# A change to a kernel

A Trainium2 kernel in raw Bass. Each change is traced through the code before it is run; then its result is given, and at the end why.

## The inputs

From the reference program:

~~~python
D_MODEL = 1024
BATCH = 1
SEQ = 512
DEPTH = 1
MEM_LEN = 256
SSD_HEADS = 16
SSD_HEAD_DIM = 64
SSD_INNER = SSD_HEADS * SSD_HEAD_DIM
SSD_GROUPS = 2
SSD_HEADS_PER_GROUP = SSD_HEADS // SSD_GROUPS
SSD_STATE = 128
SSD_CONV = 4
SSD_CONV_DIM = SSD_INNER + 2 * SSD_GROUPS * SSD_STATE
SSD_CHUNK = 128
RET_HEADS = 8
RET_QK_DIM = 64
RET_V_DIM = 128
RET_QK = RET_HEADS * RET_QK_DIM
RET_INNER = RET_HEADS * RET_V_DIM
RET_CHUNK = 128
ROPE_BASE = 10000.0
MIX_WIDTH = SSD_INNER + RET_INNER
IN_SIZES = (SSD_INNER, SSD_CONV_DIM, SSD_HEADS, RET_QK, RET_QK, RET_INNER, RET_INNER)
IN_COLS = SSD_INNER + SSD_CONV_DIM + SSD_HEADS + 2 * RET_QK + 2 * RET_INNER
XATTN_HEADS = 4
XATTN_HEAD_DIM = D_MODEL // XATTN_HEADS
D_FF = 2752
FFN_CONV = 3
ALPHA = (2.0 * DEPTH) ** 0.25
BETA = (8.0 * DEPTH) ** -0.25
EPS = 1e-5
_first_inputs = first_inputs
_narrow_inputs = first_inputs
D_CONV = D_MODEL
CONV_GROUPS = 8
CONV_WIDTH = 3
D_RNN = (5 * D_MODEL) // 4
RNN_BLOCKS = 10
def setup_inputs(seed=0):
    out = dict(first_inputs(seed))
    for name, value in second_inputs(seed + 1).items():
        if name != "x":
            out[name + "_2"] = value
    for name, value in third_inputs(seed + 2).items():
        if name != "x":
            out[name + "_3"] = value
    return out
def setup_inputs(seed=0):
    import zlib
    import numpy as np
    out = dict(_drawn_inputs(seed))
    spreads = {}
    factors = {'rnn_conv_b_2': 3.107, 'b_rg_2': 5.971, 'b_ig_2': 3.321, 'ml_conv_b_3': 5.966}
    for name, (base, spread) in spreads.items():
        noise = np.random.default_rng([zlib.crc32(name.encode()), seed]).standard_normal(out[name].shape)
        drawn = base * np.exp(spread * noise) if base else spread * noise
        out[name] = jnp.asarray(drawn.astype(out[name].dtype))
    for name, factor in factors.items():
        out[name] = (out[name] * factor).astype(out[name].dtype)
    return out
~~~

## The kernel

This version passes the check below. Parts that the changes do not touch are left out, as marked.

~~~python
from contextlib import contextmanager
import numpy as np
import concourse.bass as bass
import concourse.mybir as mybir
F32 = mybir.dt.float32
F32R = mybir.dt.float32r
U32 = mybir.dt.uint32
ACT = mybir.ActivationFunctionType
ALU = mybir.AluOpType
AX = mybir.AxisListType
P = 128
T = 512
TT = T // P
D = 1024
DT = D // P
# ... lines 16 to 19 left out
SSD_HEADS, SSD_HD, SSD_CONV = 16, 64, 4
RET_HEADS, RET_QK, RET_DV = 8, 64, 128
# ... lines 22 to 26 left out
PEER_H, PEER_K = 8, 16
NKEYS = 128
SLOTS = PEER_H * PEER_K
ROWS = 8
NSA_H, NSA_DH, N_CMP, CMP_BLOCK, CMP_STRIDE = 8, 64, 31, 32, 16
FF3_TILES = 32
NEG = -1e30
SEG = [0, 512, 896, 1152]
SEG_LEN = 1280
# ... lines 36 to 56 left out
    a, par, at = {}, [], {}
    def param(name, v):
        at[name] = (sum(p.shape[1] for p in par), v.shape[1])
# ... lines 60 to 167 left out
    eye = np.eye(P)
# ... lines 169 to 176 left out
    eps = np.tile(np.array([[1e-5, 1e-6]]), (P, 1))
# ... lines 178 to 193 left out
    center = n * CMP_STRIDE + (CMP_BLOCK - 1) * 0.5
# ... lines 195 to 202 left out
    def __init__(self, nc, name):
        self.sem, self.base = nc.alloc_semaphore(name), 0
    def at(self, n):
        return self.base + n
    def passed(self, n):
        self.base += n
class Span:
    def __init__(self, counter, n):
        self.sem, self.base = counter.sem, counter.base
        counter.passed(n)
    def at(self, n):
        return self.base + n
class Chain:
    def __init__(self, eng, counter):
        self.eng, self.counter, self.turn = eng, counter, 0
# ... lines 218 to 247 left out
    def __init__(self, src, tiles, hi, lo):
        self.src, self.tiles, self.hi, self.lo, self.made = src, tiles, hi, lo, False
def part(name, act, evac, tile=P, n=T, tokens=0, by="act", steps=0, block_diag=False, side=None, side_steps=0, side_after=None, written_out=False, pe_before=None, sync_before=None, evac_before=None, after=None, made_by=None, act_at=None, seam=None, low_by="pool", more_room=None, limit=None):
    p = Names()
    p.after, p.made_by, p.act_at, p.seam, p.low_by, p.more_room = after, made_by, act_at or {}, seam, low_by, more_room
# ... lines 253 to 255 left out
    p.name, p.act, p.evac, p.tile, p.n, p.tokens, p.by, p.steps, p.block_diag = name, act, evac, tile, n, tokens, by, steps, block_diag
# ... lines 257 to 268 left out
        p.first = s.first_slab[p.index]
# ... lines 270 to 321 left out
        unit, before, raw, hi, lo = raw_and_split(p, i, j, u, c)
# ... lines 323 to 331 left out
        unit, before, raw, hi, lo = raw_and_split(p, i, j, u, c)
# ... lines 333 to 523 left out
    for p, split, at in fresh:
# ... lines 525 to 527 left out
    def __init__(self, quanta, share, pe, act, dve, sync=None, act_end=None, lead=0, pool=None):
        self.quanta, self.share, self.pe, self.act, self.dve, self.sync, self.act_end = quanta, share, pe, act, dve, sync, act_end
        self.pool = pool
        self.lead = lead
# ... lines 532 to 546 left out
        p.first, p.slabs = s.first_slab[p.index], s.first_slab[p.index + 1] - s.first_slab[p.index]
# ... lines 548 to 559 left out
    bank = lambda n: s.ps[n % 2]
# ... lines 561 to 666 left out
def linears_in_a_row(s, parts, dve_end=None, pe_end=None, act_end=None, ending=None, sync_end=None, in_front=None):
    ahead, s.ahead = s.ahead, 0
    tiles, units, rounds, last_unit, nth, rounded = [], [], [], [], [], 0
    unit0, split0, taken = s.units, s.split_units, {"dve": s.tiles, "act": s.act_tiles}
# ... lines 671 to 675 left out
        p.first, p.slabs = s.first_slab[p.index], s.first_slab[p.index + 1] - s.first_slab[p.index]
        pieces = -(-p.kt // UNIT_K)
        p.chunks = [(c * p.kt // pieces, (c + 1) * p.kt // pieces) for c in range(pieces)]
        p.start, p.fresh, p.first_taken = len(tiles), bool(p.split) and not p.split.made, taken[p.by]
# ... lines 680 to 708 left out
    bank = lambda n: s.ps[n % BANKS]
# ... lines 710 to 738 left out
        choice = usual + ([p.more_room] if p.more_room else [])
        in_use = [last_in.get(id(x[0]), -1 if x in usual else [k for k, u in enumerate(units) if u[0] is p][0] - 1) for x in choice]
        at = in_use.index(min(in_use))
# ... lines 742 to 744 left out
    on_dve = [m for m in range(ahead, len(units)) if units[m][0].split and units[m][0].low_by == "dve"]
# ... lines 746 to 751 left out
        before = [k for k in range(m) if units[k][0].split]
# ... lines 753 to 756 left out
    with s.nc.Block() as block:
# ... lines 758 to 829 left out
        def _(act):
# ... lines 831 to 876 left out
            running = [(seam.on_act(act, first_weights(seam)), seam, p, last, start) for seam, p, last, start in seams]
# ... lines 878 to 942 left out
                    low(pool, m)
# ... lines 944 to 959 stand in the diff
            dve.wait_ge(made[0].sem, made[1] + t + 1)
            if t >= 2:
                dve.wait_ge(self.added.sem, self.added.at(t - 1))
            dve.tensor_tensor(self.total if t == DT - 1 else self.running, self.src[:, 0, :] if t == 1 else self.running, self.src[:, t, :], ALU.add).then_inc(self.added.sem, 1)
    def means(self, pe):
        pe.wait_ge(self.added.sem, self.added.at(DT - 1))
        pe.matmul(self.s.ps[6][:], self.s.ones, self.total, start=True, stop=True).then_inc(self.mean.sem, 1)
# ... lines 967 to 970 left out
    def square(self, act, t, there):
        act.wait_ge(there[0].sem, there[1])
        if t >= 2:
            act.wait_ge(self.used.sem, self.used.at(max(t - 2, 1) if self.sums_on_dve or self.most_on_dve else t - 1))
        act.activation(self.slots[t % 2], self.src[:, t, :], ACT.Square).then_inc(self.squared.sem, 1)
    def add_square(self, dve, t):
        if t:
            dve.wait_ge(self.squared.sem, self.squared.at(t + 1))
            if t >= 2:
                dve.wait_ge(self.used.sem, self.used.at(t - 1))
            dve.tensor_tensor(self.total if t == DT - 1 else self.running, self.slots[0] if t == 1 else self.running, self.slots[t % 2], ALU.add).then_inc(self.used.sem, 1)
# ... lines 982 to 986 left out
    def columns_of_early_squares(self, pe):
        pe.wait_ge(self.used.sem, self.used.at(DT - 2))
        self.columns(pe, self.total, True, False).then_inc(self.used.sem, 1)
    def columns_of_last_square(self, pe):
        pe.wait_ge(self.squared.sem, self.squared.at(DT))
        self.columns(pe, self.slots[(DT - 1) % 2], False, True).then_inc(self.used.sem, 1)
    def share_squares(self):
        self.squared, self.squared_too = (Span(self.s.row_norm_sems[k], n) for k, n in (("squared", -4), ("squared_too", 4)))
# ... lines 995 to 1023 left out
    def ready_for_root(self, act):
        act.activation(self.s.small[:, 212:213], self.s.eps[self.eps], ACT.Sqrt)
    def take_root(self, act):
# ... lines 1027 to 1034 left out
    def turn_over(self, dve):
# ... lines 1036 to 1041 left out
    def spreads(self, pe):
        pe.wait_ge(self.root.sem, self.root.at(2))
        for j in range(TT):
            mm = pe.matmul(self.s.ps[6][:, j * P:(j + 1) * P], self.col[:, j:j + 1].broadcast_to([P, P]), self.s.eye, start=True, stop=True)
        mm.then_inc(self.spread.sem, 1)
    def scale(self, dve, t, tokens=T):
        if t == 0:
            dve.wait_ge(self.spread.sem, self.spread.at(1))
# ... lines 1050 to 1064 stand in the diff
        self.split, self.made, self.round0 = split, (self.s.evac_done, made), round0
    def warm(self, pe, count):
# ... lines 1067 to 1084 stand in the diff
            self.warm(pe, 4)
            yield
        if x.sums_on_dve:
# ... lines 1088 to 1105 left out
    def spread(self, pe, x):
# ... lines 1107 to 1130 left out
    def keep_behind(self, act, k):
        if self.keep:
            act.wait_ge(self.s.act_lo.sem, self.s.act_lo.at(self.round0 + k + 1))
            self.last.shift(act, k)
    def on_act(self, act, first_weights):
# ... lines 1136 to 1142 stand in the diff
        x.take_root(act)
        yield
        if y:
            for t in range(DT):
                act.wait_ge(x.scaled.sem, x.scaled.at(t + 1))
# ... lines 1148 to 1153 left out
        first_weights()
        for k in range(DT if self.split else 0):
            self.high(act, k)
# ... lines 1157 to 1170 stand in the diff
                if t % 2 == 0 and t:
                    y.square_on_dve(dve, t - 1, (x.kept, x.kept.at(t)))
            y.square_on_dve(dve, DT - 1, (x.kept, x.kept.at(DT)))
            y.turn_over(dve)
# ... lines 1175 to 1180 left out
class WithoutRoot(Seam):
    def __init__(self, s, behind, norm, later, gain_shift, shift_ready, squares):
        Seam.__init__(self, s, behind, norm)
        self.later, self.gain_shift, self.shift_ready, self.squares = later, gain_shift, shift_ready, squares
    def high(self, act, k):
        x = self.first
        act.wait_ge(x.scaled.sem, x.scaled.at(k + 1))
        act.activation(self.split.hi(k), x.dst[:, k, :], ACT.Identity, bias=self.gain_shift[:, k:k + 1], scale=self.later.gain[:, k:k + 1]).then_inc(self.s.act_hi.sem, 1)
    def low(self, dve, k):
        x = self.first
        dve.wait_ge(self.s.act_hi.sem, self.s.act_hi.at(self.round0 + k + 1))
        dve.wait_ge(x.kept.sem, x.kept.at(k + 1))
        dve.scalar_tensor_tensor(self.split.lo(k), x.dst[:, k, :], self.later.gain[:, k:k + 1], self.split.hi(k).bitcast(F32), ALU.mult, ALU.subtract).then_inc(self.s.act_lo.sem, 1)
    def on_act(self, act, first_weights):
# ... lines 1195 to 1203 stand in the diff
        act.wait_ge(self.shift_ready.sem, self.shift_ready.at(1))
# ... lines 1205 to 1212 left out
    def add_squares(self, dve):
        y, total = self.later, self.squares[:, 0, :]
# ... lines 1215 to 1219 left out
class RootBeside(Seam):
    def __init__(self, s, behind, norm, total):
        Seam.__init__(self, s, behind, norm)
        self.total = total
    def add_made(self, dve, t):
        for k in {2: (0, 1), 3: (2, 3), 4: (4, 5), 5: (6, 7), 6: ()}.get(t, ()):
            self.first.scale(dve, k)
        for k in {3: (0, 1), 4: (2, 3), 5: (4, 5), 6: (6, 7)}.get(t, ()):
            self.low(dve, k)
    def square_made(self, act, t):
        if t == 2:
            self.first.take_root(act)
        for k in {3: (0, 1), 4: (2, 3), 5: (4, 5), 6: (6, 7)}.get(t, ()):
            self.high(act, k)
    def sum_up(self, pe, t):
        x = self.first
        if t == 1:
            pe.wait_ge(x.used.sem, x.used.at(DT - 1))
            x.columns(pe, self.total, True, True).then_inc(x.used.sem, 1)
# ... lines 1239 to 1244 stand in the diff
        yield
    def on_dve(self, dve):
        pass
class NormTwice(Seam):
    def __init__(self, s, dst, eps, gain, gain2, bias2, squares, rows, there):
        self.s, self.behind, self.src, self.dst, self.eps, self.gain, self.gain2, self.bias, self.slots = s, None, s.x, dst, eps, gain, gain2, bias2, squares
        self.third_unit, self.there = None, there
        self.pe_plan = self.act_plan = ()
        col = lambda at, n: s.small[:, at:at + n]
        self.inverse, self.both = col(208, TT), col(212, TT)
        self.weights, self.gains = col(216, 2 * DT).rearrange("p (k n) -> p k n", n=2), col(232, DT)
        sems = s.row_norm_sems
        self.weighed, self.squared, self.used, self.turned, self.root, self.spread, self.scaled, self.kept = (
            Span(sems[k], n) for k, n in (("added", 3), ("squared", 16), ("used", 16), ("turned", 4), ("root", 14), ("spread", 4), ("scaled", 8), ("kept", 8)))
        self.tiles = (range(TT - 1), range(TT - 1, TT))
        self.tokens_of = (slice(0, T - P), slice(T - P, T))
        self.rows = [rows[0:2, x] for x in self.tokens_of]
        self.row_sums = [s.ps[b][0:2, x] for b, x in zip((4, 7), self.tokens_of)]
        self.sums = [s.ps[b][:, 0:2 * TT].rearrange("p (j n) -> p j n", n=2) for b in (5, 2)]
        self.last = self
    def warm(self, pe, count):
        for _ in range(count):
            pe.matmul(self.s.ps[7][:, 0:P], self.s.ones, self.s.ones, start=True, stop=True)
    def sum_up(self, pe, t):
        pass
    def square(self, act, n, t):
        if n == 0 and t >= 2:
            act.wait_ge(self.used.sem, self.used.at(t - 1))
        act.activation(self.square_at(n, t), self.src[:, t, self.tokens_of[n]], ACT.Square).then_inc(self.squared.sem, 1)
# ... lines 1274 to 1276 left out
        k, at = divmod(t * P, T)
# ... lines 1278 to 1287 left out
        for at, j in enumerate(self.tiles[n]):
# ... lines 1289 to 1295 left out
    def second_power(self, dve, n):
        inverse, both, sums = self.of_tiles(n, self.inverse), self.of_tiles(n, self.both), self.of_tiles(n, self.sums[n])
# ... lines 1298 to 1304 left out
        both = self.of_tiles(n, self.both)
        act.wait_ge(self.root.sem, self.root.at(7 * n + 4))
        act.activation(both, both, ACT.Sqrt, bias=self.s.eps[self.eps], scale=1.0 / D).then_inc(self.root.sem, 1)
    def factors(self, dve, n):
        inverse, both = self.of_tiles(n, self.inverse), self.of_tiles(n, self.both)
# ... lines 1310 to 1313 left out
    def spreads(self, pe, n):
        pe.wait_ge(self.root.sem, self.root.at(7 * n + 7))
        for bank, col in ((4, self.both), (5, self.inverse)):
            for j in self.tiles[n]:
                mm = pe.matmul(self.s.ps[bank][:, j * P:(j + 1) * P], col[:, j:j + 1].broadcast_to([P, P]), self.s.eye, start=True, stop=True)
            mm.then_inc(self.spread.sem, 1)
    def scale(self, dve, n, t):
        x = self.tokens_of[n]
        return dve.scalar_tensor_tensor(self.dst[:, t, x], self.src[:, t, x], self.gains[:, t:t + 1], self.s.ps[4][:, x], ALU.mult, ALU.mult)
# ... lines 1323 to 1408 left out
def residual(s, scale=1.0):
# ... lines 1410 to 1412 left out
def store(dst, func=ACT.Copy, bias=None, scale=1.0):
# ... lines 1414 to 1416 left out
        return act.activation(dst(t), ps, func, bias=bias(t), scale=scale)
    return evac
def store_by_token(dst, tiles, width=256):
# ... lines 1420 to 1425 left out
    for dst, src in ((s.par[:], s.I["params"]), (s.xflat[:, 0:half], s.I["x"][:, 0:half])):
# ... lines 1427 to 1502 left out
    def warm(pe):
        pe.wait_ge(s.tables_loaded.sem, s.tables_loaded.at(16))
        for _ in range(16):
            pe.matmul(s.ps[7][:, 0:P], s.ones, s.ones, start=True, stop=True)
# ... lines 1507 to 1523 left out
        row = lambda k: s.arena[0:SSD_HEADS, k * T:(k + 1) * T]
# ... lines 1525 to 1537 left out
        act.activation(self.e, self.e, ACT.Exp, scale=-1.0).then_inc(s.rows_exp.sem, 1)
# ... lines 1539 to 1569 left out
        for k, src in enumerate((self.dt, self.acs)):
# ... lines 1571 to 1601 left out
        seg, ps = self.cb[:, g, SEG[a]:SEG[a] + seg_width(a)], s.ps[6 + n % 2]
# ... lines 1603 to 1629 left out
        first = att[:, 0:2 * T].rearrange("p (b t) -> p b t", b=2)[:, :, 0:P]
# ... lines 1631 to 1732 left out
    def __init__(self, s, decay, att):
        self.s, self.decay, self.att = s, decay, att
        self.s_ready, self.s_done, self.y_ready, self.y_done = s.beside_sems[0:4]
        self.results = s.qk.rearrange("p (e j) t -> p j e t", e=2)
# ... lines 1737 to 1776 left out
    pair = lambda o: s.arena[:, o * T:o * T + 2 * SEG_LEN].rearrange("p (e n) -> p e n", e=2)
# ... lines 1778 to 1786 left out
    def variances(pe, g):
        for u in range(4):
            pe.wait_ge(sq_ready.sem, sq_ready.at(4 * g + u + 1))
            mm = pe.matmul(s.ps[6 + g][:], s.ones, sq[:, u, :], start=u == 0, stop=u == 3)
        mm.then_inc(var_ready.sem, 1)
# ... lines 1792 to 1862 left out
    mean_ready, cen_ready, sq_ready, var_ready, std_ready, spread, applied, high_ready = s.beside_sems[0:8]
# ... lines 1864 to 1939 left out
    mixed.made = True
# ... lines 1941 to 1960 left out
    squares = [s.arena[:, k * T:(k + 1) * T] for k in (30, 31)]
# ... lines 1962 to 1979 left out
    u.q, u.k, u.keys, u.table, u.slope, u.ok, u.scale = q, k, keys, table, slope, ok, scale
    u.v, u.pieces, u.channels, u.row, u.causal = v, pieces, channels, row, causal
    return u
AHEAD = 2
PROBS = 4
def attention(s, units, attended):
    nc = s.nc
    sc_ready, shifted, exp_ready, p_ready, pt_ready, pt_done = s.norm_sems
# ... lines 1988 to 2111 left out
    attended.made = True
# ... lines 2113 to 2125 left out
ADA_GROUP = 6
def modulation(s):
    rows = s.arena[:, 44 * T:44 * T + 2 * ADA_GROUP * D].rearrange("p (j d) -> p j d", d=D)
# ... lines 2129 to 2142 left out
    def modulate(dve, step, group, only=None):
# ... lines 2144 to 2159 left out
def conv_glu(s):
# ... lines 2161 to 2186 left out
        src, dst = up[:, t % 2, :], acc[:, t % 2, :]
# ... lines 2188 to 2225 left out
        load_rows(sync, group)
# ... lines 2227 to 2241 stand in the diff
        part("w_down", Split(lambda k: gated[:, k, :], FF_TILES, s.rounded(22), s.rounded(0)), residual(s, ALPHA), by="dve", sync_before=rows_behind,
             evac_before=modulate_before, act_at={2: silu_row}, made_by=lambda k: (min(2 * k + 2, UP_TILES - 1), gated_ready, gated_ready.at(k + 1))),
# ... lines 2244 to 2250 stand in the diff
    s.gates_ready.passed(2 * DT)
# ... lines 2252 to 2269 left out
def build(nc, I, at, out, upto=99):
    s = Names()
    s.nc, s.I, s.next_part, s.tiles, s.units, s.split_units, s.ahead, s.slab_end, s.first_slab = nc, I, 0, 0, 0, 0, 0, [], [0]
# ... lines 2273 to 2281 left out
    s.small = nc.alloc_sbuf_tensor("small", [P, 256], F32)
# ... lines 2283 to 2285 left out
    s.arena = nc.alloc_sbuf_tensor("arena", [P, 74 * T], F32)
# ... lines 2287 to 2289 left out
    s.banks = nc.alloc_psum_tensor("bank", [P, 8 * T], F32)[:]
    s.ps = [s.banks[:, b * T:(b + 1) * T] for b in range(8)]
    s.eye, s.turn, s.causal, s.ones = (s.base[:, k * P:(k + 1) * P] for k in range(4))
    s.pick = s.base[:, 4 * P + 2:]
    s.eps = [s.base[:, 4 * P + k:4 * P + k + 1] for k in range(2)]
    s.col = lambda name: s.par[:, at[name][0]:at[name][0] + at[name][1]]
# ... lines 2296 to 2304 left out
    s.row_norm_sems = {k: Counter(nc, "row_norm_" + k) for k in ("added", "mean", "centred", "squared", "squared_too", "used", "summed", "root", "turned", "spread", "scaled", "kept")}
    s.ada_ready = [Counter(nc, f"ada_ready{k}") for k in range(2)]
    s.ada_silu, s.ada_used = Counter(nc, "ada_silu"), Counter(nc, "ada_used")
    s.banked, s.evacuated, s.used_pe, s.diag_ready, s.gate_final, s.combined, s.turned, s.iota_loaded, s.tokens_ready, s.tile_added = (
# ... lines 2309 to 2315 stand in the diff
    s.spatial_sems = [Counter(nc, "spatial_" + n) for n in ("mean", "centred", "squared", "var", "root", "scaled", "shifted", "turned", "taken", "masked", "mixed", "used")]
    s.memory_sems = [Counter(nc, "memory_" + n) for n in ("cols", "max", "diff", "exp", "bound", "floor", "scores", "att", "sums", "abs", "done")]
    s.heads_sems = [Counter(nc, "heads_" + n) for n in ("mean", "centred", "squared", "var", "root", "rows", "spread")]
    s.cmp_sems = [Counter(nc, "cmp_" + n) for n in ("summed", "hidden", "second", "copied")]
# ... lines 2320 to 2326 left out
def second_inputs(s, taken0, made0, convolved0, gains, beside_ax):
# ... lines 2328 to 2332 left out
    ready, taken = s.pair_sems
# ... lines 2334 to 2371 left out
        dst, src = s.rc[:, t, :], lambda k: s.rx[:, t, k:k + T]
# ... lines 2373 to 2401 left out
    square = [s.arena[:, o * T:(o + 1) * T] for o in (34, 65)]
# ... lines 2403 to 2496 left out
GROUPS = TT * PEER_H
FIRST_HEADS = 2
PIECES = 12
# ... lines 2500 to 2508 left out
def products_by(i):
    return min(2 * DT * PEER_H, 2 * DT * FIRST_HEADS + 2 + 2 * min(i + 1, DT - 1) + max(i + 2 - DT, 0))
# ... lines 2511 to 2518 stand in the diff
        self.indf = f(64, 32).rearrange("p (two k) -> p two k", two=2)
        self.top = [f(96 + PEER_K * k, PEER_K) for k in range(2)]
        self.pos = f(128, PEER_K).bitcast(U32)
        self.posf, self.row, self.column, self.number, self.second_number, self.iota = [f(144 + PEER_K * k, PEER_K) for k in range(6)]
        self.totals, self.biggest = [f(240 + k, 1) for k in range(2)], f(242, 1)
# ... lines 2524 to 2556 left out
        dve.tensor_copy(self.s.expert[:, c * PEER_K:(c + 1) * PEER_K], self.number).then_inc(self.chosen.sem, 1)
# ... lines 2558 to 2564 stand in the diff
        if n < 4:
            half, second = divmod(n, 2)
# ... lines 2567 to 2587 left out
    def weights(self, dve, step, c):
        total = self.totals[c % 2]
# ... lines 2590 to 2596 left out
class InFront:
    def __init__(self, on_sync, on_pe, on_act, on_pool, on_dve, passed):
        self.on_sync, self.on_pe, self.on_act, self.on_pool, self.on_dve, self.passed = on_sync, on_pe, on_act, on_pool, on_dve, passed
def experts(s, n, norms):
    v = s.view
    q, y = v(8, 16), s.arena[:, 62 * T:64 * T]
    keys = s.arena[:, 24 * T:28 * T].rearrange("p (c n) -> p c n", n=NKEYS)
# ... lines 2604 to 2611 stand in the diff
    assert index == s.next_part and not s.ahead
# ... lines 2613 to 2619 left out
    tokens = lambda a: s.banks[:, 4 * T:6 * T] if a % 2 == 0 else s.banks[:, 0:2 * T]
    total = s.banks[:, 6 * T:8 * T]
    last = GROUPS * PEER_K - 1
# ... lines 2623 to 2642 left out
    def on_pe(pe):
        def weights(t, k):
            w = place(t // 2).rearrange("p (k n) -> p k n", k=kt)
            return w[:, k, t % 2 * P:(t % 2 + 1) * P]
        def wait_for_weights(t):
# ... lines 2648 to 2660 stand in the diff
                begin = first_columns(t)
                if k == 0:
                    if t < 2:
                        pe.wait_ge(first_taken.sem, first_taken.at(2 * FIRST_HEADS - 1 + t))
# ... lines 2665 to 2690 left out
        def add(i):
# ... lines 2692 to 2696 left out
            for half in range(2):
                mm = pe.matmul(total[:, half * T:(half + 1) * T], diag[:, j, :], rows[:, j, D + half * T:D + (half + 1) * T],
# ... lines 2699 to 2712 stand in the diff
                add(i)
            products(range(made, products_by(i)))
            made = products_by(i)
# ... lines 2716 to 2730 left out
    def on_act(act):
        step = Chain(act, s.act_chain)
        def take_first(t):
            act.wait_ge(first_made.sem, first_made.at(t + 1))
            act.activation(q[:, t, 0:P], s.ps[t % 2][:, 0:P], ACT.Copy).then_inc(first_taken.sem, 1)
# ... lines 2736 to 2739 left out
        def weigh(i):
            at = slice(i, i + 1)
            act.wait_ge(s.dotted.sem, s.dotted.at(i + 1))
            step(act.activation(dots[:, at], dots[:, at], ACT.Gelu_apprx_tanh))
            act.activation(weight[:, at], dots[:, at], ACT.Copy, scale=s.gate[:, at]).then_inc(s.weighed.sem, 1)
        def diagonal(i):
# ... lines 2746 to 2752 stand in the diff
            choice.exp(act, c)
            take(2 * c + 1)
        for i in range(last + 1):
# ... lines 2756 to 2782 left out
    def on_dve(dve):
        step = Chain(dve, s.dve_chain)
        def dot(i):
            j = i % ROWS
# ... lines 2787 to 2794 stand in the diff
            if times == 1:
                ins = dve.tensor_scalar(y, row, weight[:, i:i + 1], None, ALU.mult)
            else:
                dve.wait_ge(s.added.sem, s.added.at(times - 1))
                ins = dve.scalar_tensor_tensor(y, row, weight[:, i:i + 1], y, ALU.mult, ALU.add)
            ins.then_inc(s.added.sem, 1)
        def combine(a):
# ... lines 2802 to 2804 left out
            else:
                dve.wait_ge(s.added.sem, s.added.at(rows_by_vector(SLOTS - 1)))
                ins = dve.tensor_tensor(y, y, total, ALU.add)
            ins.then_inc(combined.sem, 1)
        def add_tile(a):
# ... lines 2810 to 2820 stand in the diff
        for i in range(last + 1):
# ... lines 2822 to 2838 left out
    def passed():
        choice.passed()
# ... lines 2841 to 2847 stand in the diff
        for c in (used_pe, s.diag_ready):
            c.passed(rows_by_tensor(last))
        for c in (s.dotted, s.weighed):
# ... lines 2851 to 2859 left out
def third_projection(s):
    v = s.view
    s.h = v(0, 8)
    squares = [s.arena[:, k * T:(k + 1) * T] for k in (72, 73)]
# ... lines 2864 to 2869 left out
    small = 17 * T + 64
# ... lines 2871 to 2904 left out
    def make_blocks(pool):
        pool.wait_ge(s.act_taken.sem, kvc_done)
        pool.wait_ge(s.lo_made.sem, s.split_units)
        for k, pe_name in enumerate(("pe_k", "pe_v")):
            tokens = s.kvc[:, k, :].rearrange("p (m l) -> p l m", l=CMP_STRIDE)
# ... lines 2910 to 2969 left out
    def __init__(self, s, squares, root, by_token, tmp, w, b):
        self.s, self.squares, self.root, self.by_token, self.tmp, self.w, self.b = s, squares, root, by_token, tmp, w, b
        (self.mean_ready, self.centred, self.squared, self.var_ready, self.root_ready, self.scaled, self.shifted, self.turned, self.taken,
         self.masked, self.mixed, self.used) = s.spatial_sems
# ... lines 2974 to 2987 left out
    def square(self, act):
        for u in range(4):
            act.wait_ge(self.centred.sem, self.centred.at(u + 1))
            act.activation(self.squares[:, u, :], self.s.gv[:, u, :], ACT.Square).then_inc(self.squared.sem, 1)
# ... lines 2992 to 2996 left out
    def take_root(self, act):
        act.wait_ge(self.var_ready.sem, self.var_ready.at(1))
        act.activation(self.root, self.s.ps[7][:], ACT.Sqrt, bias=self.s.eps[1], scale=1.0 / (4 * P)).then_inc(self.root_ready.sem, 1)
# ... lines 3000 to 3046 left out
    def __init__(self, s, att, floor, rec):
        self.s, self.att, self.floor, self.rec = s, att, floor, rec
        self.g_col = s.small[:, 128:144].rearrange("p (a h) -> p a h", a=TT)
        (self.cols_ready, self.max_ready, self.diff_ready, self.exp_ready, self.bound_ready, self.floor_ready, self.s_ready, self.att_ready,
         self.sums_ready, self.abs_ready, self.done) = s.memory_sems
# ... lines 3052 to 3133 left out
    def __init__(self, s, squares, root):
        self.s, self.squares, self.root = s, squares, root
        self.mean_ready, self.centred, self.squared, self.var_ready, self.root_ready, self.rows_ready, self.spread_ready = s.heads_sems
# ... lines 3137 to 3146 left out
    def square(self, act):
        for g in range(4):
            act.wait_ge(self.centred.sem, self.centred.at(g + 1))
            act.activation(self.squares[:, g, :], self.s.yb[:, g, :], ACT.Square).then_inc(self.squared.sem, 1)
# ... lines 3151 to 3156 left out
    def take_root(self, act):
        s = self.s
        act.wait_ge(self.var_ready.sem, self.var_ready.at(1))
        act.activation(self.root, s.ps[6][0:4, :], ACT.Sqrt, bias=s.eps[1][0:4, :], scale=1.0 / P).then_inc(self.root_ready.sem, 1)
    def turn_over(self, dve):
        dve.wait_ge(self.root_ready.sem, self.root_ready.at(1))
        dve.reciprocal(self.root, self.root).then_inc(self.rows_ready.sem, 1)
    def spread(self, pe):
        s = self.s
        pe.wait_ge(self.rows_ready.sem, self.rows_ready.at(1))
        for g in range(4):
            pe.matmul(s.ps[2 + g][:], s.eye[0:4, g:g + 1].broadcast_to([4, P]), self.root, start=True, stop=True).then_inc(self.spread_ready.sem, 1)
# ... lines 3169 to 3291 left out
    def __init__(self, s, banks):
        self.s, self.banks = s, banks
        self.phi1 = [x.rearrange("p (i e) -> p i e", i=CMP_BLOCK) for x in s.phi1]
        self.summed, self.hidden_ready, self.second_ready, self.copied = s.cmp_sems
# ... lines 3296 to 3328 left out
class SparseAttention:
    SETS = 4
# ... lines 3331 to 3622 left out
~~~

## The check

Each version is built for the chip and then run in the instruction-level simulator with its race detector on. The run must end, and the outputs must be finite and agree with the reference within bounds. A version can fail by a data race, a semaphore race, a deadlock, NaN or inf, wrong values, a read of memory that it has not written, or a refusal by the build. The simulator fills memory that was never written with NaN and refuses most reads of bytes that still belong to an earlier tile.

## Change 1, to the kernel above

~~~diff
--- before.py
+++ after.py
@@ -944,16 +944,16 @@
     s.act_hi.passed(len(rounds))
     s.act_lo.passed(len(rounds))
 class RowNorm:
-    def __init__(self, s, src, dst, center, eps, gain, bias, total, squares, on_dve=False, by_rows=False, most_on_dve=False):
+    def __init__(self, s, src, dst, center, eps, gain, bias, total, squares, on_dve=False, by_rows=False, most_on_dve=False, col_at=208, unscaled=False):
         self.most_on_dve = most_on_dve
         self.by_rows, self.row = by_rows, squares[0][0:1, :]
         self.s, self.src, self.dst, self.center, self.eps, self.gain, self.bias = s, src, dst, center, eps, gain, bias
         self.total, self.slots, self.sums_on_dve = total, squares, on_dve
-        self.col, self.running = s.small[:, 208:208 + TT], s.ps[5]
+        self.col, self.running = s.small[:, col_at:col_at + TT], s.ps[5]
         sems = s.row_norm_sems
         self.added, self.mean, self.centred, self.squared, self.used, self.summed, self.root, self.turned, self.spread, self.scaled, self.kept = (
             Span(sems[k], n) for k, n in (("added", 7 if center else 0), ("mean", 1 if center else 0), ("centred", 8 if center else 0), ("squared", 8),
-                                          ("used", 7 if on_dve else 8), ("summed", 1 if on_dve else 0), ("root", 2), ("turned", 1 if by_rows else 0), ("spread", 1), ("scaled", 8), ("kept", 8 if bias is not None else 0)))
+                                          ("used", 7 if on_dve else 8), ("summed", 1 if on_dve else 0), ("root", 2), ("turned", 1 if by_rows else 0), ("spread", 0 if unscaled else 1), ("scaled", 0 if unscaled else 8), ("kept", 8 if bias is not None else 0)))
         self.squared_too = None
     def add(self, dve, t, made):
         if t:
@@ -1050,15 +1050,115 @@
             if self.center:
                 dve.wait_ge(self.centred.sem, self.centred.at(DT))
         dve.scalar_tensor_tensor(self.dst[:, t, 0:tokens], self.src[:, t, 0:tokens], self.gain[:, t:t + 1], self.s.ps[6][:, 0:tokens], ALU.mult, ALU.mult).then_inc(self.scaled.sem, 1)
-    def scale_others(self, dve, t, tokens, scaled):
-        dve.scalar_tensor_tensor(self.dst[:, t, tokens:T], self.src[:, t, tokens:T], self.gain[:, t:t + 1], self.s.ps[6][:, tokens:T], ALU.mult, ALU.mult).then_inc(scaled.sem, 1)
     def shift(self, act, t):
         act.activation(self.dst[:, t, :], self.dst[:, t, :], ACT.Identity, bias=self.bias[:, t:t + 1]).then_inc(self.kept.sem, 1)
+class EarlyCentred(RowNorm):
+    NEAR = 2
+    def __init__(self, s, src, gain, bias, total, square, last_square):
+        self.s, self.src, self.dst, self.eps, self.gain, self.bias = s, src, src, 0, gain, bias
+        self.total, self.square_slot, self.last_square = total, square, last_square
+        self.center, self.sums_on_dve, self.most_on_dve, self.by_rows = True, False, False, False
+        self.squares, self.offset = s.ps[5], s.ps[4]
+        self.col, self.shift_col = s.small[:, 208:208 + TT], s.small[:, 213:213 + TT]
+        sems = s.row_norm_sems
+        self.added, self.mean, self.centred, self.squared, self.used, self.root, self.spread, self.scaled, self.kept = (
+            Span(sems[k], n) for k, n in (("added", 5), ("mean", 2), ("centred", 2 * DT), ("squared", DT), ("used", DT - 1), ("root", 6), ("spread", 1), ("scaled", DT), ("kept", DT)))
+        self.squared_too = None
+    def near_mean(self, pe):
+        pe.wait_ge(self.added.sem, self.added.at(1))
+        pe.matmul(self.s.ps[6][:], self.s.ones, self.total, start=True, stop=True).then_inc(self.mean.sem, 1)
+    def take_near(self, dve, t):
+        dve.scalar_tensor_tensor(self.src[:, t, :], self.s.ps[6][:], -1.0 / (self.NEAR * P), self.src[:, t, :], ALU.mult, ALU.add).then_inc(self.centred.sem, 1)
+    def add_offset(self, dve, t):
+        dve.wait_ge(self.centred.sem, self.centred.at(t + 1))
+        if t > 3:
+            dve.wait_ge(self.added.sem, self.added.at(t - 2))
+        dve.tensor_tensor(self.total, self.src[:, 2, :] if t == 3 else self.total, self.src[:, t, :], ALU.add).then_inc(self.added.sem, 1)
+    def add_square(self, dve, t):
+        dve.wait_ge(self.squared.sem, self.squared.at(t + 1))
+        if t >= 2:
+            dve.wait_ge(self.used.sem, self.used.at(t - 1))
+        dve.tensor_tensor(self.square_slot if t == DT - 2 else self.squares, self.squares, self.square_slot, ALU.add).then_inc(self.used.sem, 1)
+    def add_made(self, dve, t, made):
+        dve.wait_ge(made[0].sem, made[1] + t + 1)
+        if t == 1:
+            dve.tensor_tensor(self.total, self.src[:, 0, :], self.src[:, 1, :], ALU.add).then_inc(self.added.sem, 1)
+        if t == 3:
+            dve.wait_ge(self.mean.sem, self.mean.at(1))
+            for u in range(4):
+                self.take_near(dve, u)
+        if t > 3:
+            self.take_near(dve, t)
+        if 3 <= t < DT - 1:
+            self.add_offset(dve, t)
+            for u in range(1, 4) if t == 3 else (t,):
+                self.add_square(dve, u)
+    def square_made(self, act, t):
+        for u in {3: range(4)}.get(t, (t,) if t > 3 else ()):
+            act.wait_ge(self.centred.sem, self.centred.at(u + 1))
+            if 2 <= u < DT - 1:
+                act.wait_ge(self.used.sem, self.used.at(u - 1))
+            to = self.squares if u == 0 else self.last_square if u == DT - 1 else self.square_slot
+            act.activation(to, self.src[:, u, :], ACT.Square).then_inc(self.squared.sem, 1)
+    def column_set(self, pe, at, src, first, last):
+        for j in range(TT):
+            mm = pe.matmul(self.s.ps[7][:, at + j:at + j + 1], src[:, j * P:(j + 1) * P], self.s.ones[:, 0:1], start=first and j == at == 0, stop=last, skip_group_check=True)
+        return mm
+    def early_sums(self, pe):
+        pe.wait_ge(self.added.sem, self.added.at(5))
+        pe.wait_ge(self.used.sem, self.used.at(DT - 2))
+        self.column_set(pe, 0, self.square_slot, True, False)
+        self.column_set(pe, TT, self.total, False, False)
+        pe.matmul(self.offset[:], self.s.ones, self.total, start=True, stop=False)
+    def last_sums(self, pe):
+        last = self.src[:, DT - 1, :]
+        pe.wait_ge(self.centred.sem, self.centred.at(DT))
+        pe.matmul(self.offset[:], self.s.ones, last, start=False, stop=True).then_inc(self.mean.sem, 1)
+        self.column_set(pe, TT, last, False, True)
+        pe.wait_ge(self.squared.sem, self.squared.at(DT))
+        self.column_set(pe, 0, self.last_square, False, True).then_inc(self.used.sem, 1)
+    def take_offset(self, dve, t):
+        dve.scalar_tensor_tensor(self.src[:, t, :], self.offset[:], -1.0 / D, self.src[:, t, :], ALU.mult, ALU.add).then_inc(self.centred.sem, 1)
+    def variances(self, dve):
+        mean, var = self.shift_col, self.col
+        dve.wait_ge(self.used.sem, self.used.at(DT - 1))
+        dve.tensor_scalar(mean, self.s.ps[7][:, TT:2 * TT], 1.0 / D, None, ALU.mult).then_inc(self.root.sem, 1)
+        dve.wait_ge(self.root.sem, self.root.at(1))
+        dve.tensor_tensor(mean, mean, mean, ALU.mult).then_inc(self.root.sem, 1)
+        dve.wait_ge(self.root.sem, self.root.at(2))
+        dve.scalar_tensor_tensor(var, self.s.ps[7][:, 0:TT], 1.0 / D, mean, ALU.mult, ALU.subtract).then_inc(self.root.sem, 1)
+        dve.wait_ge(self.root.sem, self.root.at(3))
+        dve.tensor_scalar(var, var, 0.0, None, ALU.max).then_inc(self.root.sem, 1)
+    def take_root(self, act):
+        act.wait_ge(self.root.sem, self.root.at(4))
+        act.activation(self.col, self.col, ACT.Sqrt, bias=self.s.eps[self.eps]).then_inc(self.root.sem, 1)
+    def turn_over(self, dve):
+        dve.wait_ge(self.root.sem, self.root.at(5))
+        dve.reciprocal(self.col, self.col).then_inc(self.root.sem, 1)
+    def spreads(self, pe):
+        pe.wait_ge(self.root.sem, self.root.at(6))
+        for j in range(TT):
+            mm = pe.matmul(self.s.ps[6][:, j * P:(j + 1) * P], self.col[:, j:j + 1].broadcast_to([P, P]), self.s.eye, start=True, stop=True)
+        mm.then_inc(self.spread.sem, 1)
+    def finish(self, dve):
+        dve.wait_ge(self.mean.sem, self.mean.at(2))
+        for t in range(DT):
+            self.take_offset(dve, t)
+            if t == 2:
+                self.variances(dve)
+            if t == 4:
+                self.turn_over(dve)
+    def scale(self, dve, t, tokens=T):
+        if t == 0:
+            dve.wait_ge(self.spread.sem, self.spread.at(1))
+            dve.wait_ge(self.centred.sem, self.centred.at(2 * DT))
+        dve.scalar_tensor_tensor(self.dst[:, t, 0:tokens], self.src[:, t, 0:tokens], self.gain[:, t:t + 1], self.s.ps[6][:, 0:tokens], ALU.mult, ALU.mult).then_inc(self.scaled.sem, 1)
 class Seam:
     def __init__(self, s, behind, norm, then=None, keep=False, pe_plan=(), act_plan=(), tokens=T):
         self.tokens = tokens
         self.s, self.behind, self.first, self.second, self.keep, self.pe_plan, self.act_plan = s, behind, norm, then, keep, pe_plan, act_plan
         self.last, self.third_unit = then or norm, None
+        self.centred_early = isinstance(norm, EarlyCentred)
         if then:
             then.share_squares()
     def begin(self, split, made, round0):
@@ -1067,18 +1167,31 @@
         for _ in range(0 if self.pe_plan else count):
             pe.matmul(self.s.ps[4][:, 0:P], self.s.ones, self.s.ones, start=True, stop=True)
     def add_made(self, dve, t):
-        if self.first.center:
+        if self.centred_early:
+            self.first.add_made(dve, t, self.made)
+        elif self.first.center:
             self.first.add(dve, t, self.made)
         elif self.first.most_on_dve and t >= 2:
             self.first.add_early_square(dve, t - 1)
     def square_made(self, act, t):
+        if self.centred_early:
+            self.first.square_made(act, t)
         if not self.first.center:
             self.first.square(act, t, (self.made[0], self.made[1] + t + 1))
     def sum_up(self, pe, t):
+        if self.centred_early and t == 1:
+            self.first.near_mean(pe)
         if not self.first.center and not self.first.most_on_dve:
             self.first.column_of_square(pe, t)
     def on_pe(self, pe):
         x, y = self.first, self.second
+        if self.centred_early:
+            x.early_sums(pe)
+            x.last_sums(pe)
+            self.warm(pe, 6)
+            self.spread(pe, x)
+            yield
+            return
         self.warm(pe, 4)
         if x.center:
             x.means(pe)
@@ -1136,7 +1249,7 @@
         x, y = self.first, self.second
         x.ready_for_root(act)
         yield
-        if x.center:
+        if x.center and not self.centred_early:
             for t in range(DT):
                 x.square(act, t, (x.centred, x.centred.at(t + 1)))
                 yield
@@ -1157,14 +1270,17 @@
             yield
     def on_dve(self, dve):
         x, y = self.first, self.second
-        if x.center:
+        if self.centred_early:
+            x.finish(dve)
+        elif x.center:
             for t in range(DT):
                 x.centre(dve, t)
                 if x.sums_on_dve and t >= 2:
                     x.add_square(dve, t - 1)
             if x.sums_on_dve:
                 x.add_square(dve, DT - 1)
-        x.turn_over(dve)
+        if not self.centred_early:
+            x.turn_over(dve)
         if y:
             for t in range(DT):
                 x.scale(dve, t)
@@ -1195,9 +1311,6 @@
         x, y = self.first, self.later
         x.ready_for_root(act)
         yield
-        for t in range(DT):
-            x.square(act, t, (x.centred, x.centred.at(t + 1)))
-            yield
         x.take_root(act)
         yield
         first_weights()
@@ -1239,6 +1352,19 @@
     def midway(self, pe, t):
         if t == 3:
             self.first.spreads(pe)
+class GainOnly(Seam):
+    def __init__(self, s, behind, norm, gained):
+        Seam.__init__(self, s, behind, norm)
+        self.gained = gained
+    def gain(self, act, t, tokens):
+        x = self.first
+        act.activation(x.dst[:, t, tokens], x.src[:, t, tokens], ACT.Copy, scale=x.gain[:, t:t + 1]).then_inc(self.gained.sem, 1)
+    def square_made(self, act, t):
+        act.wait_ge(self.made[0].sem, self.made[1] + t + 1)
+        self.gain(act, t, slice(0, T) if t < DT - 1 else slice(0, P))
+        Seam.square_made(self, act, t)
+    def gain_rest(self, act):
+        self.gain(act, DT - 1, slice(P, T))
     def on_pe(self, pe):
         yield
     def on_act(self, act, first_weights):
@@ -2227,15 +2353,16 @@
     tile = lambda o: s.arena[:, o * T:(o + 1) * T]
     s.n, s.ax = v(0, 8), v(45, 8)
     s.n_split = Split(lambda k: s.n[:, k, :], DT, s.rounded(8), s.rounded(0))
-    ln2 = RowNorm(s, s.x, s.x, True, 0, s.col("ln2_g"), s.col("ln2_b"), tile(0), (tile(1), tile(2)), by_rows=True)
-    ln3 = RowNorm(s, s.x, s.x, True, 0, s.col("ln3_g"), s.col("ln3_b"), tile(72), (tile(73), tile(72)), by_rows=True)
+    ln2 = EarlyCentred(s, s.x, s.col("ln2_g"), s.col("ln2_b"), tile(0), tile(1), tile(2))
+    ln3 = EarlyCentred(s, s.x, s.col("ln3_g"), s.col("ln3_b"), tile(72), tile(73), tile(70))
     norm_mix = RowNorm(s, s.x, s.n, False, 1, s.col("norm_mix"), None, None, (tile(73), tile(72)))
     squares, gain_shift = v(32, 8), s.small[:, 200:200 + DT]
     behind_down = WithoutRoot(s, "w_down", ln3, norm_mix, gain_shift, s.gain_shifted, squares)
     inverse = squares[:, DT - 1, :]
     beside_ax = RootBeside(s, "w2_ax", norm_mix, squares[:, 0, :])
-    s.norm_ffn = RowNorm(s, s.x, s.n, False, 1, s.col("norm_ffn"), None, tile(65), (tile(63), tile(64)), most_on_dve=True)
     output_begun = s.tiles + 6 * DT + 1
+    s.norm_ffn = RowNorm(s, s.x, s.n, False, 1, s.col("norm_ffn"), None, tile(65), (tile(63), tile(64)), most_on_dve=True, col_at=192, unscaled=True)
+    s.behind_output = GainOnly(s, "w2_o", s.norm_ffn, s.first_queries[2])
     linears_in_a_row(s, [
         part("w_xo", s.attended, residual(s, ALPHA), by="dve"),
         part("w_up", Split(lambda k: s.x[:, k, :], DT, s.rounded(53), s.rounded(61)), take, after=convolve, side=silu, limit=UP_TILES, seam=Seam(s, "w_xo", ln2, keep=True), more_room=room_for_weights(s, 44)),
@@ -2244,7 +2371,7 @@
         part("w2_ax", Split(None, DT, s.rounded(16), s.rounded(24)), take_scaled, by="dve", seam=behind_down, more_room=room_for_weights(s, 40),
              after=modulate_last, evac_before=root_first),
     ] + second_mixer(s, s.act_tiles + UP_TILES, s.tiles + 3 * DT, s.convolved.at(UP_TILES), gains, beside_ax), sync_end=lambda sync: load_keys(s, sync, output_begun),
-        ending=Seam(s, "w2_o", s.norm_ffn, tokens=P))
+        ending=s.behind_output)
     s.convolved.passed(RT)
     for c in s.recurrence_sems:
         c.passed(RT)
@@ -2309,7 +2436,7 @@
         Counter(nc, n) for n in ("banked", "evacuated", "used_pe", "diag_ready", "gate_final", "combined", "turned", "iota_loaded", "tokens_ready", "tile_added"))
     s.recurrence_sems = [Counter(nc, "recurrence_" + n) for n in ("gated", "decay", "tanh", "room", "root", "scanned")]
     s.gates_ready, s.gates_turned = Counter(nc, "gates_ready"), Counter(nc, "gates_turned")
-    s.first_queries = [Counter(nc, "first_queries_" + n) for n in ("made", "taken", "others_scaled")]
+    s.first_queries = [Counter(nc, "first_queries_" + n) for n in ("made", "taken", "gained")]
     s.convolved, s.opened = Counter(nc, "convolved"), Counter(nc, "opened")
     s.dotted, s.weighed, s.added = (Counter(nc, n) for n in ("dotted", "weighed", "rows_added"))
     s.beside_sems = [Counter(nc, f"beside{k}") for k in range(13)]
@@ -2511,8 +2638,9 @@
 def query_tile_done(t):
     return min(i for i in range(SLOTS) if products_by(i) >= DT * (t + 1))
 class Choice:
-    def __init__(self, s, scratch):
+    def __init__(self, s, scratch, inverse=None):
         f = lambda o, n: scratch[:, o:o + n]
+        self.inverse = inverse
         self.s = s
         self.val = f(0, 32).rearrange("p (two k) -> p two k", two=2)
         self.ind = f(32, 32).bitcast(U32).rearrange("p (two k) -> p two k", two=2)
@@ -2558,7 +2686,8 @@
     def shift(self, dve, step, c):
         top = self.top[c % 2]
         step(dve.tensor_copy(self.biggest, top[:, 0:1]))
-        dve.tensor_scalar(top, top, self.biggest, None, ALU.subtract).then_inc(self.shifted.sem, 1)
+        a = c // PEER_H
+        dve.tensor_scalar(top, top, self.biggest, self.inverse[:, a:a + 1], ALU.subtract, ALU.mult).then_inc(self.shifted.sem, 1)
     def piece(self, dve, step, c, n):
         if n == 0:
             dve.wait_ge(self.s.banked.sem, self.s.banked.at(c + 1))
@@ -2604,8 +2733,9 @@
     rows = v(28, 32).rearrange("p a t -> p (a t)").rearrange("p (j d) -> p j d", d=2 * D)
     diag = s.arena[:, 60 * T:62 * T].rearrange("p (j t) -> p j t", j=ROWS)
     s.expert, s.gate, dots, weight = s.arena[:, 64 * T:65 * T].bitcast(U32), s.arena[:, 65 * T:66 * T], s.arena[:, 66 * T:67 * T], s.arena[:, 67 * T:68 * T]
-    choice = Choice(s, s.arena[:, 68 * T:70 * T])
-    first_made, first_taken, others_scaled = s.first_queries
+    choice = Choice(s, s.arena[:, 68 * T:70 * T], s.norm_ffn.col)
+    first_made, first_taken, gained = s.first_queries
+    norm, inverse = s.norm_ffn, s.norm_ffn.col
     first_columns = lambda t: P if t < 2 * FIRST_HEADS else 0
     gate_final, combined, turned, used_pe = s.gate_final, s.combined, s.turned, s.used_pe
     index = [w[0] for w in PLAN].index("w2_q")
@@ -2648,13 +2778,19 @@
             if t % 2 == 0:
                 slab = first + t // 2
                 pe.wait_ge(s.slab_ready[slab % RING], (slab // RING + 1) * 16)
-        def first_products(t):
-            wait_for_weights(t)
-            if t >= 2:
-                pe.wait_ge(first_taken.sem, first_taken.at(t - 1))
+        def first_products(c):
+            pair = (2 * c, 2 * c + 1)
+            for u in pair:
+                wait_for_weights(u)
+            if c:
+                pe.wait_ge(first_taken.sem, first_taken.at(2 * c))
             for k in range(DT):
-                mm = pe.matmul(s.ps[t % 2][:, 0:P], weights(t, k), n[:, k, 0:P], start=k == 0, stop=k == DT - 1)
-            mm.then_inc(first_made.sem, 1)
+                if c == 0:
+                    pe.wait_ge(gained.sem, gained.at(k + 1))
+                for u in pair:
+                    mm = pe.matmul(s.ps[u % 2][:, 0:P], weights(u, k), n[:, k, 0:P], start=k == 0, stop=k == DT - 1)
+                    if k == DT - 1:
+                        mm.then_inc(first_made.sem, 1)
         def products(count):
             for m in count:
                 t, k = divmod(m, DT)
@@ -2699,14 +2835,16 @@
                                start=i % SLOTS == 0, stop=(i + 1) % SLOTS == 0)
             mm.then_inc(used_pe.sem, 1)
         for c in range(FIRST_HEADS):
-            first_products(2 * c)
-            first_products(2 * c + 1)
+            first_products(c)
             if c == 0:
+                norm.columns_of_early_squares(pe)
                 pe.wait_ge(s.loaded.sem, s.loaded.at(16))
             scores(c)
+            if c == 0:
+                norm.columns_of_last_square(pe)
         turn_tokens(0)
         made = 2 * DT * FIRST_HEADS + 2
-        pe.wait_ge(others_scaled.sem, others_scaled.at(DT))
+        pe.wait_ge(gained.sem, gained.at(DT + 1))
         products(range(made))
         for i in range(last + 1):
             if not vector_row(i):
@@ -2746,7 +2884,12 @@
             act.wait_ge(s.weighed.sem, s.weighed.at(i + 1))
             act.activation(diag[:, i % ROWS, :], s.eye, ACT.Copy, scale=weight[:, i:i + 1]).then_inc(s.diag_ready.sem, 1)
         taken = {query_tile_done(t) + 1: t for t in range(2 * FIRST_HEADS, tiles)}
-        for t in range(2 * FIRST_HEADS):
+        take_first(0)
+        take_first(1)
+        s.behind_output.gain_rest(act)
+        norm.ready_for_root(act)
+        norm.take_root(act)
+        for t in range(2, 2 * FIRST_HEADS):
             take_first(t)
         for c in range(FIRST_HEADS):
             take(2 * c)
@@ -2787,8 +2930,8 @@
             if i % SLOTS == 0:
                 dve.wait_ge(s.tokens_ready.sem, s.tokens_ready.at(i // SLOTS + 1))
             dve.wait_ge(s.gathered[j].sem, s.gathered[j].at((i // ROWS + 1) * 16))
-            row = rows[:, j, 0:D]
-            dve.scalar_tensor_tensor(row, row, 1.0, tokens(i // SLOTS), ALU.mult, ALU.mult, accum_out=dots[:, i:i + 1]).then_inc(s.dotted.sem, 1)
+            row, a = rows[:, j, 0:D], i // SLOTS
+            dve.scalar_tensor_tensor(row, row, inverse[:, a:a + 1], tokens(a), ALU.mult, ALU.mult, accum_out=dots[:, i:i + 1]).then_inc(s.dotted.sem, 1)
         def add(i):
             row, times = rows[:, i % ROWS, D:2 * D], rows_by_vector(i)
             dve.wait_ge(s.weighed.sem, s.weighed.at(i + 1))
@@ -2810,11 +2953,12 @@
             dve.wait_ge(turned.sem, turned.at(a + 1))
             tile = s.x[:, :, a * P:(a + 1) * P]
             dve.tensor_tensor(tile, tile, tokens(a).rearrange("p (k t) -> p k t", k=DT), ALU.add).then_inc(s.tile_added.sem, 1)
-        for k in range(DT):
-            s.norm_ffn.scale_others(dve, k, P, others_scaled)
         dve.wait_ge(s.iota_loaded.sem, s.iota_loaded.at(16))
         for c in range(FIRST_HEADS):
             for k in range(PIECES):
+                if c == 0 and k == PIECES - 1:
+                    norm.turn_over(dve)
+                    dve.wait_ge(norm.root.sem, norm.root.at(2))
                 choice.piece(dve, step, c, k)
         for c in range(FIRST_HEADS):
             choice.weights(dve, step, c)
@@ -2841,7 +2985,7 @@
         s.loaded.passed(16)
         s.iota_loaded.passed(16)
         s.banked.passed(GROUPS)
-        for c, times in zip(s.first_queries, (2 * FIRST_HEADS, 2 * FIRST_HEADS, DT)):
+        for c, times in zip(s.first_queries, (2 * FIRST_HEADS, 2 * FIRST_HEADS, DT + 1)):
             c.passed(times)
         for c in (combined, turned, s.tokens_ready, s.tile_added):
             c.passed(TT)
~~~

### Trace

1. The diff, in order.
- RowNorm: `col_at` and `unscaled` arguments. The inverse root column can move inside `s.small`, and the spread and scaled spans may be 0.
- `scale_others` is removed, and `EarlyCentred` is added: PSUM banks 4, 5, 6 and 7, `s.small` 208:212 and 213:217, and the row_norm semaphores.
- Seam: `centred_early` branches in `add_made`, `square_made`, `sum_up`, `on_pe`, `on_act` and `on_dve`.
- WithoutRoot.on_act: the loop of squares is removed.
- `GainOnly` is inserted after `RootBeside.midway`.
- conv_glu: ln2 and ln3 become EarlyCentred, norm_ffn gets col 192 with unscaled, and the ending becomes GainOnly.
- `first_queries[2]` is renamed to "gained".
- Choice: `inverse` is passed in, and `shift` multiplies by it.
- experts: first products run in pairs, columns of squares are taken among the scores, the root is taken on ACT, turn_over comes before the last piece, and the dot is scaled by `inverse`. The gained count becomes DT + 1.

2. EarlyCentred span counts. `added`: t=1 gives 1, and `add_offset` for t=3..6 gives 4, total 5, as in ("added", 5). `centred`: t=3 takes four, t=4..7 four more, and finish eight, total 16 = 2*DT. `used`: `add_square` for u=1..6 gives 6, plus one from `last_sums`, total 7 = DT-1. `root`: variances 4, take_root 1, turn_over 1, total 6. `mean`: near and offset, 2. All agree.

3. Is the early arithmetic sound? The near mean is summed over tiles 0 and 1 and divided by 256. Centring leaves tiles 0 and 1 summing to zero, so `total`, starting at src 2 + src 3, need not include them. The overwrite of `total` at t=3 follows `mean.at(1)`, after the ones-matmul read it. At u=0 the square goes to bank 5 and at u=1 to the slot. For u=2, ACT waits `used.at(1)`, so the slot has been consumed. For u=6 the sum goes into the slot, and u=7 uses `last_square`, a separate tile. This closes.

4. Columns in bank 7. `column_set(pe, 0, square_slot, True, False)` has start only at `first and j == at == 0`, so one start clears the bank's bits, and later columns find them clear and overwrite. The Trainium skill's page on PSUM allows this for disjoint columns. Closed.

5. Bank 4 under `on_pe`. The order on PE is:
   `x.early_sums(pe)`, `x.last_sums(pe)`, `self.warm(pe, 6)`, `self.spread(pe, x)`.
   `early_sums` and `last_sums` write `self.offset`, which is `s.ps[4]`, all 512 columns. The second matmul has `stop=True` and increments `mean` to 2. Then DVE in `finish` waits `mean.at(2)` and runs eight times
   `dve.scalar_tensor_tensor(self.src[:, t, :], self.offset[:], -1.0 / D, ...)`.
   Each reads bank 4, columns 0..511, for t=0..7.

6. What does `self.warm` touch? Its lines stand as context in the diff: `for _ in range(0 if self.pe_plan else count): pe.matmul(self.s.ps[4][:, 0:P], self.s.ones, self.s.ones, start=True, stop=True)`. This is the same bank 4, columns 0..127. Could `pe_plan` be non-empty? ln2 is used by `Seam(s, "w_xo", ln2, keep=True)`, with the default `()`. ln3 is used by WithoutRoot through `Seam.__init__(self, s, behind, norm)`, also the default. So six matmuls are issued. WithoutRoot shows no `on_pe` or `warm` of its own in the printed lines, and the ln2 seam is a plain Seam in any case.

7. Does any wait put the warm matmuls after the DVE reads? The last PE wait before them is `pe.wait_ge(self.squared.sem, self.squared.at(DT))`. ACT's eighth square needs only `centred.at(8)`, the near-centring. `take_offset` is what raises centred from 9 to 16, and no PE line before `warm` waits for more than `centred.at(DT)` = 8. `root.at(6)` is waited for only in `spread`, after the warm-up, and even that proves only that DVE reached `turn_over` after t=4. So PE can write bank 4 while DVE reads it for any t=0..7. With t=0 waiting for `mean.at(2)` and PE needing only five more small column sets before warming, the two streams overlap in practice.

8. What does that overlap mean? The Trainium skill's page on PSUM states that a TensorE write and a VectorE access of one bank and quadrant at once is a bank collision and is not arbitrated. Here even the bytes coincide, columns 0..127. The warm-up leaves 128 in each of those columns, so a late `take_offset` would also subtract 128/1024 in place of the mean. Nothing orders the pair.

9. The insertion of GainOnly. The after text places `class GainOnly` directly after `midway`. The lines `def on_pe(self, pe): yield`, `def on_act` and `def on_dve: pass` that used to close RootBeside now follow `gain_rest`. Does RootBeside still have them? No line between its header and GainOnly defines them, so it inherits Seam's versions. For norm_mix, `Seam.on_dve` then calls `x.turn_over` a second time, and `Seam.on_act` calls `x.take_root` again. The root span of 2 has already been filled by `square_made` at t=2 and the turn-over, so those waits are already met, and ACT and DVE may touch `small[:, 208:212]` unordered. Parts of those methods are left out, but the repeated calls are printed. This comes later, behind w2_ax.

10. experts. ACT `gain` makes seven full tiles and one of columns 0..127, eight increments, and `gain_rest` makes the ninth. PE waits `gained.at(k + 1)` and later `gained.at(DT + 1)`, matching the passed count. `columns_of_early_squares` waits `used.at(6)`; `add_early_square` runs for t=2..7, six times by its name. `turn_over` on DVE is followed by `root.at(2)`, so `inverse` exists before `shift`. Whether bank 7 is otherwise busy then lies in left-out lines.

11. Weighing. The bank 4 fault occurs in the seam behind w_xo, on the printed lines, with no wait between the PE writes and the DVE reads. The doubled norm_mix calls come later and would again show as unordered accesses. Wrong values could follow from either, but the race detector meets the bank 4 conflict first. The forecast is a data race on PSUM bank 4 between the warm-up matmuls and `take_offset`.

Verdict before the run: it fails with a data race (chance of passing: 4 in 100).

### Result

The version failed with a data race.

~~~text
PsumBankConflict: PSUM bank conflict (core 0): DVE READ(bank) and the earlier PE WRITE(bank) both use PSUM bank 4, partitions 0-31, and nothing orders them: the earlier instruction is PE instruction #2782 and engine DVE is only synchronized with PE instructions through #2772.
Prior Instruction I-5789 :  PE Matmult out=[dt.float32@bank_set+2048:[[4096, 128], [1, 128]]] in=[dt.float32@base_tables_set+384:[[529, 128], [1, 128]], dt.float32@base_tables_set+384:[[529, 128], [1, 128]]] start_tensor_calc=True stop_tensor_calc=True tile_size=(128, 128) tile_position=(0, 0) 
Current Instruction I-11146 : DVE TensorScalarPtr wait:S[row_norm_mean]>=3 out=[dt.float32@x_res_set:[[4096, 128], [1, 512]]] in=[dt.float32@bank_set+2048:[[4096, 128], [1, 512]], -0.0009765625, dt.float32@x_res_set:[[4096, 128], [1, 512]]] op0=AluOpType.mult reverse0=False op1=AluOpType.add reverse1=False apply_transpose=False is_tensor_scalar_addr=False is_scalar_tensor_tensor=True is_tensor_tensor_scan=False negate_second_output=False  update:S[row_norm_centred]++1
~~~

## Trying a fix

Steps 5 to 8 found it: PE #2782 is a `warm` matmul into bank 4, and DVE, synchronized through #2772, is in `take_offset` at `row_norm_mean` >= 3. Bank 6 is already free there. Step 9's displaced `RootBeside` methods are restored too.

~~~diff
--- before.py
+++ after.py
@@ -1189,5 +1189,6 @@
             x.early_sums(pe)
             x.last_sums(pe)
-            self.warm(pe, 6)
+            for _ in range(6):
+                pe.matmul(self.s.ps[6][:, 0:P], self.s.ones, self.s.ones, start=True, stop=True)
             self.spread(pe, x)
             yield
@@ -1353,4 +1354,10 @@
         if t == 3:
             self.first.spreads(pe)
+    def on_pe(self, pe):
+        yield
+    def on_act(self, act, first_weights):
+        yield
+    def on_dve(self, dve):
+        pass
 class GainOnly(Seam):
     def __init__(self, s, behind, norm, gained):
~~~

Before the warm-up PE has waited for `centred.at(DT)`, so all eight reads of the near mean in bank 6 are over, and `spreads` later overwrites that bank in queue order. Bank 4 keeps the offset. `RootBeside` again gives its root and spread increments once, so its spans hold. The main risk is a further fault in the left-out lines, such as bank 7 among the scores or columns 192 to 195, which the run never reached. Chance of passing: 60 in 100.

The patched version failed with a data race.

~~~text
PsumBankConflict: PSUM bank conflict (core 0): PE WRITE(bank) and the earlier DVE READ(bank) both use PSUM bank 4, partitions 0-31, and nothing orders them: the earlier instruction is DVE instruction #519 and engine PE is only synchronized with DVE instructions through #516. Two engines may not access one 2048-byte PSUM bank within the same 32-partition quadrant at the same time, reads included and whether or not their bytes overlap (here partitions 0-127 on DVE and 0-127 on PE): the bank is one single-ported RAM per partition and the hardware does not arbitrate. On trn2 the NEFF runs to completion and NRT reports TRAINIUM_NC_ERROR_TYPE_PSUM_COLLISION (NRT_EXEC_COMPLETED_WITH_ERR, code 1004), a colliding read can return corrupted data and a colliding Activation or DVE write is mostly dropped; measured for every pairing of a PE write, an Activation read or write and a DVE read or write in one block, clean across quadrants and across banks. Order the two with a semaphore wait, or put them on different banks. (neuron-cc's scheduler fences such pairs, in a pass concourse does not run; Ti
~~~

### A second try, on top of the first

The named pair is gone from the first report, so moving the six matmuls was right but fell short: PE writes bank 4 again beside `take_offset`. The message is cut before it prints the instructions. DVE #519 lies three past #516. If #516 is the reciprocal, `root.at(6)` leaves the offsets of tiles 5, 6 and 7 open; if it is the last near-centring, tiles 0, 1 and 2 are open. Both counts fit, so the write likely sits in the left-out `Seam.spread` or in what PE issues after it. A repair by a wait has to put all eight reads before either place. `centred` reaches 16 only with the eighth `take_offset`, so PE can wait for `centred.at(2 * DT)` before `spread` is entered. A wait inside `spreads` could come too late.

~~~diff
--- before.py
+++ after.py
@@ -1191,4 +1191,5 @@
             for _ in range(6):
                 pe.matmul(self.s.ps[6][:, 0:P], self.s.ones, self.s.ones, start=True, stop=True)
+            pe.wait_ge(x.centred.sem, x.centred.at(2 * DT))
             self.spread(pe, x)
             yield
~~~

The wait puts every DVE read of bank 4 before any PE write that follows, in `spread` or behind it. It makes no cycle: the eight offsets and `turn_over` need `mean.at(2)`, `used.at(DT - 1)` and the root of ACT, all supplied before PE stops. No count changes. What remains is a fault of the later seams or of the query products, which neither run is known to have reached. Chance of passing: 66 in 100.

The patched version passed the check.

The passing run confirms that, once PE waits for all eight `take_offset` reads, no conflict remains in the simulator; the patched version was not run on a chip. The second writer stands in no printed line and no printed message names it; it is likely another call of `warm`, whose line still names `s.ps[4]`, and if so that line is the other place to mend. The second try also said that the root of ACT is supplied before PE stops; it need not be, but it depends only on increments that PE has given by then. The wait orders more than needed: `spreads` into bank 6 no longer overlaps the last offsets. The `RootBeside` hunk was never tested alone.

## Why change 1 failed

The Trainium skill's page on PSUM decides it: a TensorE write beside a VectorE read of one bank and quadrant is a collision, which the hardware does not arbitrate. By that page the chip raises `PSUM_COLLISION`, the run ends with status 1004 and colliding reads mostly return wrong data. Before the change the printed centred norm kept its mean in bank 6 and its running sum in bank 5, so filler matmuls into bank 4 met none of its printed reads.

The trace in hindsight. Steps 5 to 7 decided the first failure. Step 7 has one false count: "PE needing only five more small column sets before warming". After the `mean` increment `last_sums` makes two sets of four, eight matmuls. The trace looked only at the printed `self.warm(pe, 6)`; the second run showed that PE writes bank 4 once more beside the offset's reads.

Step 9's second fault is real in the printed code: `RootBeside` lost its empty `on_pe`, `on_act` and `on_dve` to `GainOnly` and fell back on those of `Seam`. The patched version restores all three. What the loss would have caused was not run, and the claim that the waits "are already met" rests on left-out lines. The step's "the repeated calls are printed" is true of `take_root` only: no printed line makes the first call of `turn_over` for `norm_mix`. The doubt in step 10 about bank 7 raised no failure in the patched version under the simulator.

To carry over. When a change gives a PSUM bank a new result that another engine reads, look for every other access to that bank, filler matmuls included, through all callers of their helper, and find what orders each pair that two engines make on one quadrant of it. When a class is inserted after a method, check which class keeps the methods that follow.
